# A change to a kernel

A Trainium2 kernel in Tile. Each change is traced through the code before it is run; then its result is given, and at the end why.

## The inputs

From the reference program:

~~~python
D_MODEL = 2048
BATCH = 1
SEQ = 512
DEPTH = 1
PLE_DIM = 256
ATTN_WIDTH = D_MODEL // 2
CONV_WIDTH = D_MODEL - ATTN_WIDTH
HEAD_DIM = 64
N_Q_HEADS = ATTN_WIDTH // HEAD_DIM
N_KV_HEADS = 4
GQA_GROUP = N_Q_HEADS // N_KV_HEADS
KV_WIDTH = N_KV_HEADS * HEAD_DIM
WINDOW = 128
BLOCK = 128
ROT_DIM = HEAD_DIM // 4
ROPE_THETA = 500000.0
CONV_K = 3
CONV_GROUPS = 16
EPS = 1e-6
NEG_INF = -1e30
SEG_WIDTHS = (ATTN_WIDTH, KV_WIDTH, KV_WIDTH, ATTN_WIDTH,
              CONV_WIDTH, CONV_WIDTH, CONV_WIDTH, CONV_WIDTH)
IN_WIDTH = sum(SEG_WIDTHS)
SPLITS = [int(v) for v in np.cumsum(SEG_WIDTHS)[:-1]]
kernel_name = "hymba_swa_sink_shortconv_ple"
_drawn_inputs = setup_inputs
def setup_inputs(seed: int = 0) -> dict:
    key = jax.random.key(seed)
    ks = jax.random.split(key, 16)
    f32 = jnp.float32
    nrm = lambda k, shape, scale: jax.random.normal(k, shape, f32) * scale
    return {
        "x": nrm(ks[0], (BATCH, SEQ, D_MODEL), 1.0),
        "p": nrm(ks[1], (DEPTH, BATCH, SEQ, PLE_DIM), 1.0),
        "norm_gain": 1.0 + nrm(ks[2], (DEPTH, D_MODEL), 0.02),
        "w_in": nrm(ks[3], (DEPTH, D_MODEL, IN_WIDTH), D_MODEL ** -0.5),
        "q_norm_gain": 1.0 + nrm(ks[4], (DEPTH, HEAD_DIM), 0.02),
        "k_norm_gain": 1.0 + nrm(ks[5], (DEPTH, HEAD_DIM), 0.02),
        "attn_sinks": nrm(ks[6], (DEPTH, N_Q_HEADS), 0.5),
        "conv_w": nrm(ks[7], (DEPTH, CONV_K, CONV_WIDTH), CONV_K ** -0.5),
        "w_out": nrm(ks[8], (DEPTH, D_MODEL, D_MODEL), D_MODEL ** -0.5),
        "ple_gate_norm_gain": 1.0 + nrm(ks[9], (DEPTH, D_MODEL), 0.02),
        "w_ple_gate": nrm(ks[10], (DEPTH, D_MODEL, D_MODEL), D_MODEL ** -0.5),
        "b_ple_gate": nrm(ks[11], (DEPTH, D_MODEL), 0.01),
        "w_ple_proj": nrm(ks[12], (DEPTH, PLE_DIM, D_MODEL), PLE_DIM ** -0.5),
        "ple_norm_gain": 1.0 + nrm(ks[13], (DEPTH, D_MODEL), 0.02),
    }
def setup_inputs(seed=0):
    import zlib
    import numpy as np
    out = dict(_drawn_inputs(seed))
    spreads = {}
    factors = {'norm_gain': 3.79,
     'q_norm_gain': 180.33,
     'k_norm_gain': 154.707,
     'attn_sinks': 200.0,
     'ple_gate_norm_gain': 200.0,
     'b_ple_gate': 200.0,
     'ple_norm_gain': 200.0}
    for name, (base, spread) in spreads.items():
        noise = np.random.default_rng([zlib.crc32(name.encode()), seed]).standard_normal(out[name].shape)
        drawn = base * np.exp(spread * noise) if base else spread * noise
        out[name] = __import__('jax').numpy.asarray(drawn.astype(out[name].dtype))
    for name, factor in factors.items():
        out[name] = (out[name] * factor).astype(out[name].dtype)
    return out
~~~

## The kernel

This version passes the check below. Parts that the changes do not touch are left out, as marked.

~~~python
from contextlib import ExitStack
import numpy as np
import concourse.bass as bass
import concourse.tile as tile
from concourse import mybir
from concourse._compat import with_exitstack
F32 = mybir.dt.float32
F32R = mybir.dt.float32r
AF = mybir.ActivationFunctionType
ALU = mybir.AluOpType
E = mybir.EngineType
P = 128
T = 512
D = 2048
KT = D // P
NB = T // P
HD = 64
NH = 16
NKV = 4
ROT = 16
EPS = 1e-6
NEG = -1e30
TQ, TK, TV, TGA, TCB, TCC, TCH, TGC = 0, 8, 10, 12, 20, 28, 36, 44
def f32(ap):
    return ap.bitcast(F32)
@with_exitstack
def hymba_layer(ctx: ExitStack, tc: tile.TileContext, io):
    nc = tc.nc
    PSUM = bass.MemoryType.PSUM
    ctx.enter_context(tc.manual_schedule(engines={E.PE}))
    others = {E.Activation, E.DVE, E.SP, E.Pool}
    const = ctx.enter_context(tc.tile_pool(name="const", bufs=1))
    dram = ctx.enter_context(tc.tile_pool(name="dram", bufs=1, space=bass.MemoryType.DRAM))
    small = ctx.enter_context(tc.tile_pool(name="small", bufs=4))
    hsp = ctx.enter_context(tc.tile_pool(name="hsp", bufs=32, reuse_waits="tile"))
    rowp = ctx.enter_context(tc.tile_pool(name="rowp", bufs=4, side="right", reuse_waits="tile"))
    wx = ctx.enter_context(tc.tile_pool(name="wx", bufs=4, side="right", reuse_waits="tile"))
    spl = ctx.enter_context(tc.tile_pool(name="spl", bufs=3, side="right", reuse_waits="tile"))
    quad = ctx.enter_context(tc.tile_pool(name="quad", bufs=4, side="right", reuse_waits="tile"))
    ps_t = ctx.enter_context(tc.tile_pool(name="ps_t", bufs=2, space=PSUM))
    pools, ps_abc = {"x": wx}, []
    def open_pools(stack):
        def pool(name, bufs, **kw):
            return stack.enter_context(tc.tile_pool(name=name, bufs=bufs, reuse_waits="tile", **kw))
        pools.update(
            y=pool("wy", 4, side="right"), s=pool("ws", 3, side="right"), io=pool("io_p", 4, side="right"),
            fx=pool("fx", 20),
        )
        ps_abc[:] = [pool(f"ps_{i}", 1, space=PSUM, **({"side": "right"} if i == 2 else {})) for i in range(3)]
    def itile(name):
        return pools["io"].tile([P, T], F32, tag="io", name=name)
    def qtile(name):
        return quad.tile([P, 2, T], F32, tag="q", name=name)
    def cload(name, shape):
        t = const.tile(shape, F32, name=name)
        nc.gpsimd.dma_start(t, io[name])
        return t
    tt, stt = nc.vector.tensor_tensor, nc.vector.scalar_tensor_tensor
    groups = [(io["w_mid"], n) for n in range(5)] + [(io["w_out"], n) for n in range(2)] + [(io["w_ple_gate"], n) for n in range(2)]
    NG = len(groups)
    chunks = [(0, 1, 2, 3)] * 5 + [(0, 1, 3, 2), (0, 1, 2, 3), (0, 1, 3, 2), (0, 1, 3, 2)]
    LATE = (5, 7)
# ... lines 63 to 77 left out
    PER = len(steps) // NG
    MIX, GATE = 5 * PER, 7 * PER
    limit = [PER]
    before, after = {}, {}
    def soon(table, s, fn, *args):
        table.setdefault(s, []).append((fn, args))
# ... lines 84 to 93 left out
    SLOTS = {"x": 4, "y": 4, "s": 3}
    summed = set()
    def split_of(g, f, c):
        return at_step[g, f, c] < len(weights)
    def done_with(key):
        g, name, c = key
        last, then = {"x": (7, None), "y": (4, None), "s1": (3, 6), "s0": (2, 4)}[name]
        return split_of(g, last, c) and (then is None or (then, g, c) in summed)
    def load_more(streams="xys"):
        while True:
# ... lines 104 to 113 left out
            t = got[key] = pools[stream].tile([P, 2, T], F32, tag="w", name="w" + key[1])
# ... lines 115 to 121 left out
    def add_block(t, g, r, j, c):
        w, n = groups[g]
        nc.gpsimd.dma_start(t, w[n, r, j, c], accum_op=ALU.add)
    def load_again(g, c):
        w, n = groups[g]
        nc.sync.dma_start(got[g, "x", c], w[n, 0, 1, c])
    at_sum = [0]
    def sums(upto):
        while at_sum[0] <= min(upto, limit[0] - 1):
# ... lines 131 to 133 left out
            if f == 5 and g not in T1_BY_DMA:
                tt(y, y, x, op=ALU.add)
            elif f in (6, 4):
                if not split_of(g, {6: 5, 4: 6}[f], c):
                    return
                tt(y, y, got[g, "s1" if f == 6 else "s0", c], op=ALU.add)
            elif f == 7 and g not in T3_BY_DMA:
                tt(x, y, x, op=ALU.subtract)
            summed.add((f, g, c))
            at_sum[0] += 1
    def new_split():
        return [spl.tile([P, 2, T], F32R, name=name) for name in ("wh", "wl")]
    def halves(h, l, src):
        nc.scalar.copy(h, src)
        tt(l, src, f32(h), op=ALU.subtract)
    def prepare(upto):
        while len(weights) <= min(upto, limit[0] - 1):
            load_more()
            sums(len(weights))
            g, f, c = steps[len(weights)]
            src = got[g, {1: "x", 7: "x", 3: "s1", 2: "s0"}.get(f, "y"), c]
            weights.append(new_split())
            halves(*weights[-1], src)
        load_more()
    psum = {}
    def run_step(s, forms):
# ... lines 160 to 168 left out
        first, last = c == mine[0][2], c == mine[-1][2]
        if start and first:
            if (g, acc) == (NG - 1, "a"):
                ps = [ps_t.tile([P, T], F32, name="pst") for _ in range(2)]
            else:
                ps = ps_abc[("abc".index(acc) + max(g - 1, 0)) % 3].tile([P, 2, T], F32, name="psp")
# ... lines 175 to 179 left out
        def products(t, f=f, c=c, wh=wh, wl=wl, first=first, last=last):
            for i in range(2):
                _, h, l = forms[2 * c + i][f]
                h, l = (a[:, t * P : (t + 1) * P] for a in (h, l))
                for n, (a, w) in enumerate(((h, wh), (l, wh), (h, wl))):
                    nc.tensor.matmul(
                        ps[t], a, w[:, i], start=start and first and i == 0 and n == 0,
                        stop=last and i == 1 and n == 2, skip_group_check=not start,
                    )
# ... lines 189 to 211 left out
    def home_pool(home):
        return pools["fx"] if home == "fx" else homes[home]
    def take_home():
        home = max(room, key=room.get)
        assert room[home] > 0
        room[home] -= 1
        return home
    def spare(name):
        home = take_home()
        t = home_pool(home).tile([P, T], F32, tag=home, name=name)
        homes_of[id(t)] = home, t
        return t
    def let_go(t):
        room[homes_of.pop(id(t))[0]] += 1
    def h_slot(home):
        return home, home_pool(home).tile([P, 2, 2 * P], F32R, tag=home, name="form")
    def form_slot():
        return h_slot(take_home())
    def power(ms, out):
        e = half_neg[:, : int(np.prod(ms.shape[1:]))]
        if len(ms.shape) == 3:
            e = e.rearrange("p (a b) -> p a b", a=ms.shape[1])
        nc.gpsimd.tensor_tensor(out, ms, e, op=ALU.pow)
    def inv_rms(sq, name, ms=None):
        if ms is None:
            ms = small.tile([P, NB], F32, name="ms")
        nc.vector.tensor_reduce(ms, sq, axis=mybir.AxisListType.X, op=ALU.add)
        nc.vector.tensor_scalar(ms, ms, 1.0 / D, EPS, op0=ALU.mult, op1=ALU.add)
        r = const.tile([P, NB], F32, name="r_" + name)
        power(ms, r)
        return r
    def column(r, t, b):
        return r[:, 2 * t + b : 2 * t + b + 1]
    def take(q, g, acc, sign):
        nc.scalar.activation(q, psum[g, acc], AF.Copy, scale=sign)
    def join(q, g, acc, op):
        tt(q, q, psum[g, acc], op=op)
    def quarters(g, qs, s0):
        def first(t, n, acc, sign):
            qs[t, n] = qtile("z")
            take(qs[t, n], g, acc, sign)
        a1 = max(at_step[g, 1, c] for c in range(4))
        soon(before, a1 + 1, first, 0, 0, "a", 1.0)
        soon(before, s0 + 8, first, 1, 1, "b", -1.0)
        soon(before, s0 + 15, first, 0, 1, "a", -1.0)
        soon(after, s0 + 16, lambda: join(qs[0, 1], g, "b", ALU.subtract))
        soon(before, s0 + 21, lambda: join(qs[1, 1], g, "a", ALU.subtract))
        soon(after, s0 + 26, lambda: join(qs[0, 0], g, "c", ALU.add))
    attn_dram, low_dram = ([dram.tile([2 * P, T], F32, name=f"{x}{j}") for j in range(NKV)] for x in "al")
    conv_dram = [dram.tile([P, T], F32, name=f"c{i}") for i in range(4)]
    mix_dram = [dram.tile([P, T], F32, name=f"m{i}") for i in range(8)]
    tap_dram = [dram.tile([T, T], F32, name=f"t{i}") for i in range(3)]
    h_dram = [[dram.tile([P, T], F32, name=f"h{j}{i}") for i in range(4)] for j in range(8)]
    e_dram = [[dram.tile([P, 2, T], F32, name=f"e{t}{n}") for n in range(4)] for t in range(2)]
    esq, x2sq, xsq = (const.tile([P, NB, 4], F32, name=n) for n in ("esq", "x2sq", "xsq"))
    tokens = io["x_tok"].rearrange("b p n -> p b n")
    def part(ap, t, n):
        return ap[:, 2 * t : 2 * t + 2, n * T : (n + 1) * T]
# ... lines 270 to 272 left out
    eps_tok = const.tile([P, NB], F32, name="eps_tok")
    norm_g = const.tile([P, KT], F32, name="norm_gain")
    nc.scalar.dma_start(norm_g, io["norm_gain"])
    half_neg = const.tile([P, 32], F32, name="half_neg")
    nc.vector.memset(half_neg, -0.5)
    zeros = itile("zeros")
    nc.vector.memset(zeros[:, :P], 0.0)
    nc.scalar.activation(half_neg[:, 31:], zeros[:, :1], AF.Copy, bias=-0.5)
    warm_ps = ps_t.tile([P, T], F32, name="pst")
# ... lines 282 to 284 left out
    def load_kv():
        t, c = pools["s"].tile([P, 2, T], F32, tag="w", name="raw"), len(kv_raw)
        xt = qtile("x") if c > 3 else pools["y"].tile([P, 2, T], F32, tag="w", name="x")
        kv_raw.append(t)
        xpair.append(xt)
        for i in range(2):
            nc.sync.dma_start(xt[:, i], io["x"][2 * c + i])
            nc.sync.dma_start(t[:, i], io["w_kv"][c][:, i])
# ... lines 293 to 301 left out
    nsink = const.tile([P, NH], F32, name="nsink")
    nc.gpsimd.tensor_scalar(nsink, sink, -1.0, None, op0=ALU.mult)
    kq_g = const.tile([P, 1], F32, name="kq")
# ... lines 305 to 307 left out
    turns = [const.tile([P, 2, NB, ROT], F32, name=f"turn{i}") for i in range(2)]
    for i in range(2):
        for n in range(2):
            for p in range(2):
                gain = rope_g[:, i, p * half : (p + 1) * half].unsqueeze(1).broadcast_to([P, NB, half])
                nc.gpsimd.tensor_tensor(
                    turns[i][:, n, :, p * half : (p + 1) * half], trig[:, (n + p) % 2], gain, op=ALU.mult
                )
    def rope(z, which, blocks, junk):
        nb, nh = z.shape[1], z.shape[2]
        t = junk("rope")[:, : 2 * nb * nh * ROT].rearrange("p (n b h d) -> p n b h d", n=2, b=nb, h=nh)
        for n in range(2):
            w = turns[which][:, n, blocks].unsqueeze(2).broadcast_to([P, nb, nh, ROT])
            tt(t[:, n], z[:, :, :, :ROT], w, op=ALU.mult)
        tt(z[:, :, :, :half], t[:, 0, :, :, :half], t[:, 0, :, :, half:], op=ALU.subtract)
        tt(z[:, :, :, half:ROT], t[:, 1, :, :, :half], t[:, 1, :, :, half:], op=ALU.add)
    hs, kv_split = [], []
    hq = [{} for _ in range(8)]
    g7 = []
    def split_w(c, i=None):
        if not i:
            kv_split.append(new_split())
        if i is None:
            halves(*kv_split[c], kv_raw[c])
        elif c + i == 0:
            h, l = (w[:, 0] for w in kv_split[0])
            nc.vector.tensor_copy(h, kv_raw[0][:, 0])
            tt(l, kv_raw[0][:, 0], f32(h), op=ALU.subtract)
        else:
            halves(*(w[:, i] for w in kv_split[c]), kv_raw[c][:, i])
    def scale_x(k):
        x = xpair[k // 2][:, k % 2]
        nc.scalar.activation(x, x, AF.Copy, scale=norm_g[:, k : k + 1])
    def split_x(k):
        x, g = xpair[k // 2][:, k % 2], norm_g[:, k : k + 1]
        h, l = (hsp.tile([P, T], F32R, tag="h", name="hs" + n) for n in "hl")
        if k < 4:
            nc.scalar.activation(h, x, AF.Copy, scale=g)
            stt(l, x, g, f32(h), op0=ALU.mult, op1=ALU.subtract)
        else:
            scale_x(k)
            halves(h, l, x)
        hs.append((h, l))
    def quarter_of(j, i, n):
        return xpair[j][:, n, i * 2 * P : (i + 1) * 2 * P]
    def form_sums(j):
        a11, a21, a12, a22 = (quarter_of(j, i, n) for n in range(2) for i in range(2))
        if j % 2 == 0:
            g7.append(itile("g7"))
        tt(a22, a22, a21, op=ALU.subtract)
        tt(g7[j // 2][:, j % 2 * 2 * P : (j % 2 + 1) * 2 * P], a11, a21, op=ALU.subtract)
        stt(a11, a11, -1.0, a22, op0=ALU.mult, op1=ALU.subtract)
        stt(a21, a12, -1.0, a11, op0=ALU.mult, op1=ALU.subtract)
    def flat(t):
        return t.rearrange("p a b -> p (a b)")
    def one_form(j, key, src, i):
        home, s = form_slot()
        halves(s[:, 0], s[:, 1], src)
        hq[j][key] = [home], s[:, 0], s[:, 1]
        nc.gpsimd.dma_start(h_dram[j][i], f32(flat(s)))
    def form5(j):
        one_form(j, 5, quarter_of(j, 1, 1), 0)
    def form63(j):
        (ha, h), (la, l) = form_slot(), form_slot()
        halves(flat(h), flat(l), xpair[j][:, 0])
        hq[j][6], hq[j][3] = ([], h[:, 0], l[:, 0]), ([ha, la], h[:, 1], l[:, 1])
        nc.gpsimd.dma_start(h_dram[j][1], f32(flat(h)))
        nc.gpsimd.dma_start(h_dram[j][2], f32(flat(l)))
    def form7(j):
        one_form(j, 7, g7[j // 2][:, j % 2 * 2 * P : (j % 2 + 1) * 2 * P], 3)
    def of_h(j):
        (h1, l1), (h2, l2) = hs[2 * j], hs[2 * j + 1]
        lo, hi = slice(0, 2 * P), slice(2 * P, T)
        return {1: ([], h1[:, lo], l1[:, lo]), 2: ([], h2[:, lo], l2[:, lo]), 4: ([], h2[:, hi], l2[:, hi])}
    kv_ps = [ps_abc[1 + t // 2] for t in (0, 2)]
    kv_ps = [p.tile([P, 2, T], F32, name="psp") for p in kv_ps]
    for i in range(2):
        split_w(0, i)
        split_x(i)
    for c in range(8):
        if c > 1:
            form63(c - 2) if c - 2 < 6 else None
        if c < 7:
            if c:
                split_w(c + 1)
            for i in range(2):
                if c == 0:
                    split_w(1, i)
                split_x(2 * c + 2 + i)
        else:
            prepare(1)
        if c < 2:
            for i in range(2):
                scale_x(2 * c + i)
        form_sums(c)
        form5(c)
        if c < 5:
            load_kv()
        elif c < 7:
            load_more("xy")
        for i in range(2):
            k = 2 * c + i
            for n, (a, w) in enumerate(((0, 0), (1, 0), (0, 1))):
                for t in range(NB):
                    nc.tensor.matmul(
                        kv_ps[t // 2][:, t % 2], hs[k][a][:, t * P : (t + 1) * P], kv_split[c][w][:, i],
                        start=k == 0 and n == 0, stop=k == KT - 1 and n == 2,
                    )
    for j in range(8):
        hq[j].update(of_h(j))
    kv = [rowp.tile([P, T], F32, tag="rows", name="kv") for _ in range(NB)]
    def k_of(b):
        return kv[b][:, : NKV * HD].rearrange("p (h d) -> p h d", d=HD)
    tok = {}
    qs = {}
    msk = small.tile([P, NB, NKV], F32, name="msk", bufs=1)
    def evict_kv():
        for b in range(NB):
            nc.scalar.copy(kv[b], kv_ps[b // 2][:, b % 2])
    xpart = {}
    def load_xpart(t, n, b=None):
        if b is None:
            xpart[t, n] = qtile("xp")
            nc.sync.dma_start(xpart[t, n], tokens[:, 2 * t : 2 * t + 2, n * T : (n + 1) * T])
        else:
            xpart[t, n, b] = itile("xp")
            nc.sync.dma_start(xpart[t, n, b], io["x_tok"][2 * t + b][:, n * T : (n + 1) * T])
    def square_xpart(t, n):
        for b in range(2):
            z = xpart[t, n][:, b] if (t, n) in xpart else xpart[t, n, b]
            nc.scalar.activation(z, z, AF.Square, accum_out=xsq[:, 2 * t + b, n : n + 1])
    rx2_tok = const.tile([P, NB], F32, name="rx2_tok")
    def token_scale_x():
        ms = small.tile([P, NB], F32, name="ms")
        tok["x"] = inv_rms(xsq, "x", ms)
        nc.vector.tensor_scalar(eps_tok, ms, EPS, None, op0=ALU.mult)
    def token_scale_x2():
        tt(rx2_tok, tok["x"], tok["x"], op=ALU.mult)
    def head_sums(z, out, junk):
        sq = junk.rearrange("p (h d) -> p h d", d=HD)
        nc.scalar.activation(sq, z, AF.Square)
        nc.vector.tensor_reduce(out, sq, axis=mybir.AxisListType.X, op=ALU.add)
    def head_rstd(ms, eps):
        stt(ms, ms, 1.0 / HD, eps.unsqueeze(2).broadcast_to(ms.shape), op0=ALU.mult, op1=ALU.add)
        power(ms, ms)
    def square_k(b):
        head_sums(k_of(b), msk[:, b], itile("sqk")[:, : NKV * HD])
    def scale_k(b):
        tt(k_of(b), k_of(b), msk[:, b].unsqueeze(2).broadcast_to([P, NKV, HD]), op=ALU.mult)
        rope(kv[b][:, : NKV * HD].rearrange("p (o h d) -> p o h d", o=1, d=HD), 1, slice(b, b + 1), mtile)
    def q_of(t, n):
        return qs[t, n].rearrange("p b (h d) -> p b h d", d=HD)
    rq = {}
    def square_q(t, n, b, junk):
        if b == 0:
            rq[t, n] = small.tile([P, 2, 8], F32, name="msq", bufs=4)
        head_sums(q_of(t, n)[:, b], rq[t, n][:, b], junk("sqq"))
    def rstd_q(t, n):
        blocks = slice(2 * t, 2 * t + 2)
        head_rstd(rq[t, n], eps_tok[:, blocks])
    def rope_q(t, n):
        rope(q_of(t, n), 0, slice(2 * t, 2 * t + 2), mtile)
    quarters(0, qs, 0)
    soon(after, 0, evict_kv)
    soon(after, 5, form63, 6)
    soon(after, 6, form63, 7)
    for j, s in enumerate((6, 6, 7, 7, 9, 9, 10, 10)):
        soon(after, s, form7, j)
    jobs = [io["w_in"][TCC, 0], io["w_ple_proj"][0], io["w_in"][TCC, 1], io["w_ple_proj"][1],
            io["w_in"][TCH, 0], io["w_ple_proj"][2], io["w_ple_proj"][3], io["w_in"][TCH, 1]]
    for i in range(1, 4):
        jobs += [io["w_in"][t + i, c] for t in (TCC, TCH) for c in range(2)]
    raws, splits, job = {}, {}, [0]
    def blocks_of(t):
        return t.rearrange("p a (b c) -> p (a b) c", c=P)
    def fetch(upto):
        for j in range(len(raws), min(upto + 1, len(jobs))):
            raws[j] = wx.tile([P, 2, T], F32, tag="w", name="raw")
            nc.sync.dma_start(blocks_of(raws[j]), jobs[j])
    def want(upto):
        fetch(upto + 2)
        for j in range(len(splits), min(upto + 1, len(jobs))):
            splits[j] = new_split()
            halves(*splits[j], raws[j])
    def next_job(ahead=1):
        want(job[0] + ahead)
        job[0] += 1
        return splits[job[0] - 1]
    for i, (load, square) in enumerate(((7, 11), (7, 12), (11, 14), (12, 16))):
        soon(after, load, load_xpart, 0, i)
        soon(after, square, square_xpart, 0, i)
    for i, (load, square) in enumerate(((11, 15), (12, 16), (15, 19), (16, 20))):
        for b in range(2):
            soon(after, load, load_xpart, 1, i, b)
        soon(after, square, square_xpart, 1, i)
    for b in range(NB):
        soon(after, 20 + b // 2, square_k, b)
    soon(after, 21, token_scale_x)
    soon(after, 22, token_scale_x2)
    soon(after, 21, lambda: head_rstd(msk, eps_tok))
    for t in range(2):
        for b in range(2):
            soon(after, 21 + t + b, square_q, t, 1, b, itile)
        soon(after, 23 + t, rstd_q, t, 1)
    r_dram = dram.tile([NB, P], F32, name="rows_r")
    soon(after, 23, lambda: nc.gpsimd.dma_start(r_dram.rearrange("b p -> p b"), rx2_tok))
    ptile = []
    def load_p():
        ptile.append(wx.tile([P, 2, T], F32, tag="w", name="pt"))
        nc.sync.dma_start(ptile[0], io["p"].rearrange("k p t -> p k t"))
    soon(after, 23, lambda: fetch(0))
    soon(after, 23, load_p)
    soon(after, 24, lambda: fetch(2))
    soon(after, 26, lambda: want(0))
    for s in range(PER):
        run_step(s, hq)
    assert not after and not before
    qs[1, 0] = qtile("z")
    take(qs[1, 0], 0, "a", 1.0)
    room.update(h=0, rows=0, fx=0)
    first_part.close()
    head.close()
    second = ExitStack()
    kk = second.enter_context(tc.tile_pool(name="kk", bufs=4, reuse_waits="tile"))
    vvp = second.enter_context(tc.tile_pool(name="vvp", bufs=1, reuse_waits="tile"))
    ap = second.enter_context(tc.tile_pool(name="ap", bufs=2, reuse_waits="tile"))
    misc = second.enter_context(tc.tile_pool(name="misc", bufs=10, side="right", reuse_waits="tile"))
    pe = second.enter_context(tc.tile_pool(name="pe", bufs=1, side="right", reuse_waits="tile"))
    cw = second.enter_context(tc.tile_pool(name="cw", bufs=2, side="right", reuse_waits="tile"))
    ps_s = second.enter_context(tc.tile_pool(name="ps_s", bufs=2, space=PSUM, reuse_waits="tile"))
    ps_g = second.enter_context(tc.tile_pool(name="ps_g", bufs=2, space=PSUM, reuse_waits="tile"))
    ps_o = second.enter_context(tc.tile_pool(name="ps_o", bufs=1, space=PSUM, side="right", reuse_waits="tile"))
    ps_m = second.enter_context(tc.tile_pool(name="ps_m", bufs=1, space=PSUM, side="right", reuse_waits="tile"))
    def mtile(name):
        return misc.tile([P, T], F32, tag="m", name=name)
    later = []
    clock = [0]
    def at(when, fn):
        later.append((when, len(later), fn))
    def tick():
        clock[0] += 1
        for item in sorted(x for x in later if x[0] <= clock[0]):
            later.remove(item)
            item[2]()
    def flush():
        while later:
            tick()
    def gemm_tile(ps, mids=None):
        for k in range(KT):
            if mids and k in mids:
                mids[k]()
            if k % 8 == 0:
                wh, wl = (blocks_of(w) for w in next_job())
            ah, al = hs[k]
            for n, (w, a) in enumerate(((wh, ah), (wh, al), (wl, ah))):
                nc.tensor.matmul(ps, w[:, k % 8], a, start=k == 0 and n == 0, stop=k == KT - 1 and n == 2)
            if k % 2:
                tick()
        return ps
    pts = [pe.tile([P, 2, T], F32R, name="pts" + x) for x in "hl"]
    halves(*pts, ptile[0])
    for b in range(NB):
        scale_k(b)
    for t in range(2):
        rope_q(t, 1)
        for b in range(2):
            at(9 + 2 * t + b, lambda t=t, b=b: square_q(t, 0, b, mtile))
        at(11 + 2 * t, lambda t=t: rstd_q(t, 0))
        at(14 + 3 * t, lambda t=t: rope_q(t, 0))
    mask = cw.tile([P, P], F32, name="mask", bufs=1)
    nc.gpsimd.dma_start(mask, io["mask"])
    is_prev = mask.bitcast(mybir.dt.uint32).unsqueeze(1).broadcast_to([P, 2, P])
    vv = vvp.tile([P, NB, NKV, 2, HD], F32R, name="vv")
    vd = vvp.tile([P, NB - 1, NKV, 2, HD], F32R, name="vd")
    khh, kll, both_k = [None] * NKV, [None] * NKV, [None] * NKV
    rx2 = mtile("rx2")
    nc.sync.dma_start(rx2, r_dram.rearrange("(o b) p -> o (b p)", o=1).broadcast_to([P, T]))
    def make_k(t):
        kr = mtile("kr")
        pb = ps_m.tile([P, T], F32, name="psm")
        for b in range(NB):
            nc.tensor.transpose(pb[:, b * P : (b + 1) * P], kv[b][:, t * P : (t + 1) * P], ident)
        nc.scalar.activation(kr, pb, AF.Copy, scale=kq_g)
        for hf in range(2):
            j = 2 * t + hf
            own, oth = slice(hf * HD, hf * HD + HD), slice((1 - hf) * HD, (1 - hf) * HD + HD)
            both_k[j] = kk.tile([P, 2, T], F32R, tag="k", name="khl")
            khh[j], kll[j] = both_k[j][:, 0], both_k[j][:, 1]
            nc.scalar.copy(khh[j][own], kr[own])
            nc.scalar.copy(khh[j][oth], kr[own])
            tt(kll[j][own], kr[own], f32(khh[j][own]), op=ALU.subtract)
            tt(kll[j][oth], kr[own], f32(khh[j][own]), op=ALU.subtract)
    def make_v():
        for b in range(NB):
            src = kv[b][:, NKV * HD :].rearrange("p (h d) -> p h d", d=HD)
            hi, r = vv[:, b, :, 0], tok["x"][:, b : b + 1]
            nc.scalar.activation(hi, src, AF.Copy, scale=r)
            stt(vv[:, b, :, 1], src, r, f32(hi), op0=ALU.mult, op1=ALU.subtract)
    def make_vd():
        def of(b):
            return kv[b][:, NKV * HD :].rearrange("p (h d) -> p h d", d=HD), tok["x"][:, b : b + 1]
        for b in range(NB - 1):
            d = mtile("vd")[:, : NKV * HD].rearrange("p (h d) -> p h d", d=HD)
            (prev, r_prev), (own, r_own) = of(b), of(b + 1)
            nc.scalar.activation(d, own, AF.Copy, scale=r_own)
            stt(d, prev, r_prev, d, op0=ALU.mult, op1=ALU.subtract)
            nc.scalar.copy(vd[:, b, :, 0], d)
            tt(vd[:, b, :, 1], d, f32(vd[:, b, :, 0]), op=ALU.subtract)
    at(4, lambda: make_k(1))
    at(6, make_v)
    at(7, lambda: make_k(0))
    at(8, make_vd)
    rs = const.tile([P, NB, NH], F32, name="rs")
    negms = small.tile([P, NB, NH], F32, name="negms", bufs=1)
    pad = small.tile([P, 32], F32, name="pad", bufs=1)
    def turn_q(j, t):
        pt = ps_m.tile([P, T], F32, name="psm")
        for b in range(2):
            for f in range(2):
                s = j % 2 * 2 * P + f * P
                i = 2 * b + f
                nc.tensor.transpose(pt[:, i * P : (i + 1) * P], qs[t, j // 2][:, b, s : s + P], ident)
        st, st2 = (rowp.tile([P, T], F32R, tag="rows", name="st") for _ in range(2))
        low = misc.tile([P, T], F32R, tag="m", name="low")
        halves(st, low, pt)
        nc.gpsimd.dma_start(st2[:HD], st[HD:])
        nc.gpsimd.dma_start(st2[HD:], low[HD:])
        turned[j, t, 0], turned[j, t, 1] = st, st2
        return lambda: nc.gpsimd.dma_start(st[HD:], low[:HD])
    turned = {}
    def attention(j, n, when):
        cell = {}
        def scores():
            sc = [ps_s.tile([P, 2, 2 * P], F32, name="pss") for _ in range(2)]
            ks = slice((n - 1) * P, (n + 1) * P)
            for r in range(4):
                i = 2 * (n % 2) + r // 2
                q = turned[j, n // 2, r % 2][:, i * P : (i + 1) * P]
                out = sc[r // 2][:, r % 2]
                if n:
                    nc.tensor.matmul(out, q, khh[j][:, ks], start=True, stop=False)
                    nc.tensor.matmul(out, q, kll[j][:, ks], start=False, stop=True)
                else:
                    nc.tensor.matmul(out, q, both_k[j][:, :, :P], start=True, stop=True)
            t = ap.tile([P, 4, P], F32, name="prob", bufs=3)
            here = (slice(None), n, slice(4 * j, 4 * j + 4))
            negm, sums = negms[here], rs[here]
            r_q = rq[n // 2, j // 2][:, n % 2, 4 * (j % 2) : 4 * (j % 2) + 4]
            if n:
                for i in range(2):
                    both = t[:, 2 * i : 2 * i + 2]
                    nc.vector.tensor_copy(both, sc[i][:, :, P:])
                    nc.vector.copy_predicated(both, is_prev, sc[i][:, :, :P])
                nc.vector.tensor_reduce(negm, t, axis=mybir.AxisListType.X, op=ALU.max)
            else:
                for i in range(2):
                    high = t[:, 2 * i : 2 * i + 2]
                    nc.vector.tensor_copy(high, sc[i][:, :, :P])
                    tt(high, sc[i][:, :, P:], high, op=ALU.add)
                for r in range(4):
                    nc.vector.tensor_tensor_reduce(
                        t[:, r], t[:, r], mask, 1.0, NEG, ALU.add, ALU.max, negm[:, r : r + 1])
            tt(negm, negm, r_q, op=ALU.mult)
            stt(negm, negm, -1.0, nsink[:, 4 * j : 4 * j + 4], op0=ALU.mult, op1=ALU.min)
            for r in range(4):
                nc.scalar.activation(
                    t[:, r], t[:, r], AF.Exp, scale=r_q[:, r : r + 1], bias=negm[:, r : r + 1],
                    accum_out=sums[:, r : r + 1],
                )
            cell["t"] = t
        def turn():
            pt = ps_t.tile([P, T], F32, name="pst")
            for r in range(4):
                nc.tensor.transpose(pt[:, r * P : (r + 1) * P], cell["t"][:, r], ident)
            h, l = (ap.tile([P, T], F32R, name=x, bufs=1) for x in ("pth", "ptl"))
            halves(h, l, pt)
            cell["pt"] = [(vv[:, n, j], h), (vv[:, n, j], l)]
            if n:
                for src, name in ((h, "pph"), (l, "ppl")):
                    x = ap.tile([P, T], F32R, name=name, bufs=1)
                    nc.gpsimd.affine_select(
                        x, src, pattern=[[0, 4], [-1, P]], compare_op=ALU.is_gt, fill=0.0,
                        base=0, channel_multiplier=1,
                    )
                    cell["pt"].append((vd[:, n - 1, j], x))
        def values():
            po = ps_o.tile([P, 4, P], F32, name="pso")
            for i, (w, x) in enumerate(cell["pt"]):
                w = w.rearrange("p s d -> p (s d)")
                nc.tensor.matmul(po, w, x, start=i == 0, stop=i == len(cell["pt"]) - 1)
            up = mtile("up").rearrange("p (r t) -> p r t", t=P)
            nc.scalar.copy(up, po)
            for i, x in enumerate((attn_dram, low_dram)):
                rows = x[j].rearrange("(r d) (n t) -> d r n t", d=HD, n=NB)[:, :, n]
                nc.gpsimd.dma_start(rows, up[i * HD : (i + 1) * HD])
        if n % 2 == 0:
            at(when - 5, lambda: cell.update(last=turn_q(j, n // 2)))
            at(when - 4, lambda: cell["last"]())
        at(when, scores)
        at(when + 5, turn)
        at(when + 8, values)
    pgs = []
    def load_pg(n):
        pgs.append(mtile("pg"))
        nc.sync.dma_start(pgs[n], io["ple_norm_gain"][:, n * T : (n + 1) * T])
    def e_block(n):
        pg = pgs[n]
        if n < 3:
            load_pg(n + 1)
        ws = next_job()
        banks = [flat(ps_s.tile([P, 2, 2 * P], F32, name="pss")) for _ in range(2)]
        banks += [ps_t.tile([P, T], F32, name="pst") for _ in range(2)]
        def take_e(t):
            e = mtile("e")
            nc.scalar.activation(e, banks[t], AF.Square, accum_out=esq[:, t, n : n + 1])
            e = mtile("e")
            tt(e, banks[t], pg, op=ALU.mult)
            nc.gpsimd.dma_start(e_dram[t // 2][n][:, t % 2], e)
        for t in range(NB):
            for k in range(2):
                h, l = (a[:, k, t * P : (t + 1) * P] for a in pts)
                for i, (a, w) in enumerate(((h, ws[0]), (l, ws[0]), (h, ws[1]))):
                    nc.tensor.matmul(banks[t], a, w[:, k], start=k == 0 and i == 0, stop=k == 1 and i == 2)
            for i in (t,):
                take_e(i)
    load_pg(0)
    order = [(j, n) for j in (2, 3, 0, 1) for n in range(NB)]
    for u, (j, n) in enumerate(order):
        attention(j, n, 13 + 35 * u // 15)
    mids = {0: {8: lambda: e_block(0)}, 1: {k: lambda n=n: e_block(n) for n, k in ((1, 0), (2, 4), (3, 8))}}
    for i in range(4):
        ps = gemm_tile(ps_g.tile([P, T], F32, name="psg"), mids.get(2 * i))
        zc = mtile("zc") if i < 3 else rowp.tile([P, T], F32, tag="rows", name="zc")
        tt(zc, ps, rx2, op=ALU.mult)
        if i == 3:
            break
        ps = gemm_tile(ps_g.tile([P, T], F32, name="psg"), mids.get(2 * i + 1))
        u = cw.tile([P, T + HD], F32, name="u", bufs=1)
        nc.gpsimd.memset(u[:, 0:2], 0.0)
        tt(u[:, 2 : T + 2], ps, zc, op=ALU.mult)
        y = mtile("yconv")
        nc.scalar.activation(y, u[:, 0:T], AF.Copy, scale=convw[:, 0, i : i + 1])
        for s in (1, 2):
            stt(y, u[:, s : s + T], convw[:, s, i : i + 1], y, op0=ALU.mult, op1=ALU.add)
        nc.gpsimd.dma_start(conv_dram[i], y)
    flush()
    for n in range(NB):
        tt(negms[:, n], negms[:, n], sink, op=ALU.add)
    nc.scalar.activation(negms, negms, AF.Exp)
    tt(rs, rs, negms, op=ALU.add)
    nc.vector.reciprocal(rs, rs)
    r_e = inv_rms(esq, "e")
    second.close()
    ctx.enter_context(tc.manual_schedule(engines=others))
    open_pools(ctx)
    limit[0] = len(steps)
    fetch(len(jobs))
    def make_forms(raw, tmp, slot, drop, move=None):
        out, g, left = {}, {}, {"raw0": 3, "raw1": 3, "57": 3, "63": 1}
        def block(i, j):
            return raw[j][:, i * 2 * P : (i + 1) * 2 * P]
        def used(*names):
            for n in names:
                left[n] -= 1
                if not left[n]:
                    drop(raw[int(n[3])] if n.startswith("raw") else g[n])
        def one(key, src):
            home, s = slot()
            halves(s[:, 0], s[:, 1], src)
            out[key] = [home], s[:, 0], s[:, 1]
        def two(keys, src):
            (ha, h), (la, l) = slot(), slot()
            halves(flat(h), flat(l), src)
            for i, key in enumerate(keys):
                out[key] = [ha, la] if i else [], h[:, i], l[:, i]
        def g57():
            g["57"] = tmp()
            tt(g["57"][:, : 2 * P], block(1, 1), block(1, 0), op=ALU.subtract)
            tt(g["57"][:, 2 * P :], block(0, 0), block(1, 0), op=ALU.subtract)
            used("raw0", "raw1")
        def g63():
            g["63"] = tmp()
            g6, g3 = g["63"][:, : 2 * P], g["63"][:, 2 * P :]
            stt(g6, block(0, 0), -1.0, g["57"][:, : 2 * P], op0=ALU.mult, op1=ALU.subtract)
            stt(g3, block(0, 1), -1.0, g6, op0=ALU.mult, op1=ALU.subtract)
            used("raw0", "raw1", "57")
        def f1():
            one(1, block(0, 0))
            used("raw0")
        def f5():
            one(5, g["57"][:, : 2 * P])
            used("57")
        def f7():
            one(7, g["57"][:, 2 * P :])
            used("57")
        def f63():
            two((6, 3), g["63"])
            used("63")
        def f24():
            src = raw[1]
            if move is not None:
                src = move()
                nc.scalar.copy(src, raw[1])
                used("raw1")
            two((2, 4), src)
            if move is None:
                used("raw1")
        return out, {"g57": g57, "g63": g63, "1": f1, "5": f5, "63": f63, "7": f7, "24": f24}
    def new_pair(into, j, move=False):
        raw = [spare("raw") for _ in range(2)]
        into[j], work = make_forms(raw, lambda: spare("g"), form_slot, drop=let_go, move=(lambda: itile("g")) if move else None)
        pairs[id(into), j] = raw, work
    def pieces(into, j, names):
        for n in names.split():
            pairs[id(into), j][1].pop(n)()
    def turn(j, quads, evict):
        for i in range(2):
            pt = ps_t.tile([P, 4, P], F32, name="pst")
            f = (2 * j + i) % 4
            for b in range(4):
                nc.tensor.transpose(pt[:, b], quads[b // 2][:, b % 2, f * P : (f + 1) * P], ident)
            evict(i, pt.rearrange("p b t -> p (b t)"))
    def silu(q, t, src=None):
        for b in range(2):
            nc.scalar.activation(q[:, b], (q if src is None else src)[:, b], AF.Silu, scale=column(tok["x"], t, b))
    def square_group(g):
        s0, q = g * PER, {}
        quarters(g, q, s0)
        def times(t, src):
            for b in range(2):
                stt(q[t, 0][:, b], src()[:, b], column(rx2_tok, t, b), q[t, 1][:, b], op0=ALU.mult, op1=ALU.mult)
        def last():
            q[1, 0] = qtile("z")
            times(1, lambda: psum[g, "a"])
        taps = []
        def load_taps():
            for i in range(3):
                taps.append(itile("tap"))
                nc.sync.dma_start(taps[i], io["conv_rows"][i])
        def tap(i, t, home):
            out = q[home]
            tt(out, q[t, 0], taps[i].unsqueeze(1).broadcast_to([P, 2, T]), op=ALU.mult)
            nc.gpsimd.dma_start(part(tap_dram[i].rearrange("(b p) n -> p b n", p=P), t, 0), out)
        soon(after, s0 + 24, load_taps)
        soon(after, s0 + 27, times, 0, lambda: q[0, 0])
        soon(after, s0 + 28, last)
        for i, t, home, s in (
            (2, 0, (0, 1), 27), (1, 0, (1, 1), 28), (0, 0, (0, 0), 29),
            (2, 1, (0, 1), 32), (1, 1, (0, 1), 36), (0, 1, (1, 0), 37),
        ):
            soon(after, s0 + s, tap, i, t, home)
    def conv_group(g):
        s0, q, yc = g * PER, {}, []
        quarters(g, q, s0)
        soon(after, s0 + 17, lambda: silu(q[0, 1], 0))
        soon(after, s0 + 21, lambda: silu(q[1, 1], 1))
        def times(t, src):
            for b in range(2):
                stt(q[t, 0][:, b], src()[:, b], column(tok["x"], t, b), q[t, 1][:, b], op0=ALU.mult, op1=ALU.mult)
        def last():
            q[1, 0] = qtile("z")
            times(1, lambda: psum[g, "a"])
        if g == 2:
            def load_y(i):
                yc.append(itile("yc"))
                nc.sync.dma_start(yc[i], conv_dram[i])
            def evict(i, pt):
                tt(yc[i], pt, yc[i], op=ALU.mult)
                return yc[i]
            for i in range(4):
                soon(after, s0 + 24, load_y, i)
        else:
            def load_tap(i, b):
                n, rows = 2 - i, tap_dram[i]
                if n == 0:
                    yc.append(itile("yc"))
                    nc.sync.dma_start(yc[b], rows[b * P : (b + 1) * P])
                else:
                    p = n if b == 0 else 0
                    nc.gpsimd.dma_start(yc[b][p:], rows[b * P + p - n : (b + 1) * P - n], accum_op=ALU.add)
            def times_y(t):
                for b in range(2):
                    z = q[t, 1][:, b]
                    tt(z, z, yc[2 * t + b], op=ALU.mult)
            def evict(i, pt):
                m = itile("m")
                nc.scalar.copy(m, pt)
                return m
# ... lines 896 to 900 left out
        def store(j, i, pt):
            nc.gpsimd.dma_start(mix_dram[4 * g - 8 + 2 * j + i], evict(2 * j + i, pt))
# ... lines 903 to 907 left out
    def load_raw(j, src):
        new_pair(mixf, j, move=j == 4)
        for i in range(2):
            nc.sync.dma_start(pairs[id(mixf), j][0][i], src[(2 * j + i) % 8])
    def add_low(j):
        nc.gpsimd.dma_start(attn_dram[j], low_dram[j], accum_op=ALU.add, max_dma_last_dim=T)
    for j in range(NKV):
        soon(after, 2 * PER + 4 + 5 * j, add_low, j)
    attn_tiles = [attn_dram[i // 2][i % 2 * P : (i % 2 + 1) * P] for i in range(8)]
    def attn_group(g):
        s0, q = g * PER, {}
        quarters(g, q, s0)
        def normalise(t, n, b, h):
            for i in range(4 * h, 4 * h + 4):
                z = q[t, n][:, b, i * HD : (i + 1) * HD]
                nc.scalar.activation(z, z, AF.Copy, scale=rs[:, 2 * t + b, 8 * n + i : 8 * n + i + 1])
        def normalise_wide(t, n, h):
            z = q[t, n][:, :, 4 * h * HD : 4 * (h + 1) * HD].rearrange("p b (h d) -> p b h d", d=HD)
            r = rs[:, 2 * t : 2 * t + 2, 8 * n + 4 * h : 8 * n + 4 * h + 4]
            tt(z, z, r.unsqueeze(3).broadcast_to([P, 2, 4, HD]), op=ALU.mult)
        def last():
            q[1, 0] = qtile("z")
            silu(q[1, 0], 1, psum[g, "a"])
            for h in range(2):
                normalise_wide(1, 0, h)
        def times(j):
            raw = pairs[id(mixf), j][0]
            turn(j, [q[t, (j - 4) // 2] for t in range(2)], lambda i, pt: tt(raw[i], pt, raw[i], op=ALU.mult))
# ... lines 936 to 964 left out
    x2_dram = [[dram.tile([P, 2, T], F32, name=f"x2{t}{n}") for n in range(4)] for t in range(2)]
    x2q = {}
    def out_group(g):
        s0, first = g * PER, 2 * (g - 5)
        def new(t, n):
            x2q[t, first + n] = qtile("x2")
            return x2q[t, first + n]
        def take(t, n, acc, sign):
            nc.scalar.activation(new(t, n), psum[g, acc], AF.Copy, scale=sign)
        def join(t, n, acc, op):
            q = x2q[t, first + n]
            tt(q, q, psum[g, acc], op=op)
        def add_x(t, n):
            nc.gpsimd.dma_start(x2q[t, first + n], part(tokens, t, first + n), accum_op=ALU.add)
        def load_x(t, n):
            nc.sync.dma_start(new(t, n), part(tokens, t, first + n))
        def done(t, n):
            x = x2q[t, first + n]
            for b in range(2):
                nc.scalar.activation(
                    itile("junk"), x[:, b], AF.Square, accum_out=x2sq[:, 2 * t + b, first + n : first + n + 1]
                )
            nc.gpsimd.dma_start(x2_dram[t][first + n], x)
        a1 = max(at_step[g, 1, c] for c in range(4))
        soon(before, a1 + 1, take, 0, 0, "a", 1.0)
        soon(after, s0 + 15, add_x, 0, 0)
# ... lines 991 to 998 left out
        soon(after, s0 + 22, done, 0, 1)
        soon(after, s0 + 26, join, 0, 0, "c", ALU.add)
        soon(after, s0 + 28, join, 1, 0, "a", ALU.add)
        soon(after, s0 + 28, done, 0, 0)
        soon(after, s0 + 29, done, 1, 0)
    gatef = {}
    def reload(t, n):
        x2q[t, n] = qtile("x2")
        nc.sync.dma_start(x2q[t, n], x2_dram[t][n])
    def turn_x2(j):
        new_pair(gatef, j, move=j == 4)
        raw = pairs[id(gatef), j][0]
        turn(j, [x2q[t, j // 2] for t in range(2)], lambda i, pt: nc.scalar.activation(
            raw[i], pt, AF.Copy, scale=gate_g[:, 2 * j + i : 2 * j + i + 1]))
# ... lines 1013 to 1029 left out
    def token_scale():
        r_2.append(inv_rms(x2sq, "x2"))
        n_2.append(const.tile([P, NB], F32, name="nr_x2"))
        nc.gpsimd.tensor_scalar(n_2[0], r_2[0], -1.0, None, op0=ALU.mult)
        over_r2.append(eps_tok)
        nc.vector.reciprocal(over_r2[0], r_2[0])
    soon(after, s2 + 3, token_scale)
    out = io["out"].rearrange("b p n -> p b n")
    def gate_group(g):
        s0 = g * PER
        q, ext = {}, {}
        def load_b(tile=itile):
            ext["b"] = tile("gb")
            nc.sync.dma_start(ext["b"], io["b_ple_gate"][2 * (g - 7)][:, 0])
        def take(t, n, acc, r):
            q[t, n] = qtile("z")
            for b in range(2):
                nc.scalar.activation(q[t, n][:, b], psum[g, acc][b], AF.Copy, scale=column(r[0], t, b))
        def add_b(t, n):
            nc.gpsimd.dma_start(q[t, n], io["b_ple_gate"][2 * (g - 7) + n], accum_op=ALU.add)
        def join(t, n, acc, r):
            z = q[t, n]
            for b in range(2):
                stt(z[:, b], psum[g, acc][b], column(r[0], t, b), z[:, b], op0=ALU.mult, op1=ALU.add)
        def whole(t, n, b):
            stt(q[t, n][:, b], psum[g, "a"][b], column(r_2[0], t, b), ext["b"], op0=ALU.mult, op1=ALU.add)
        def bias_first():
            ps = psum[g, "a"][1]
            stt(ps, ext["b"], column(over_r2[0], 1, 1), ps, op0=ALU.mult, op1=ALU.add)
        def load_e(t, n, tile=itile):
            ext[t, n] = [tile("e") for _ in range(2)]
            for b in range(2):
                nc.sync.dma_start(ext[t, n][b], e_dram[t][2 * (g - 7) + n][:, b])
        def sigmoid(t, n):
            nc.scalar.activation(q[t, n], q[t, n], AF.Sigmoid)
        def times_e(t, n, b, cols=slice(0, T)):
            z = q[t, n]
            stt(z[:, b, cols], z[:, b, cols], column(r_e, t, b), ext[t, n][b][:, cols], op0=ALU.mult, op1=ALU.mult)
        def add_x2(t, n):
            nc.gpsimd.dma_start(q[t, n], x2_dram[t][2 * (g - 7) + n], accum_op=ALU.add)
        def store(t, n):
            engine = nc.gpsimd if g == 7 else nc.sync
            engine.dma_start(part(out, t, 2 * (g - 7) + n), q[t, n])
        def finish(t, n, s):
            soon(after, s, sigmoid, t, n)
            for b in range(2):
                soon(after, s + 1, times_e, t, n, b)
            soon(after, s + 1, add_x2, t, n)
            soon(after, s + 5, store, t, n)
        a1 = max(at_step[g, 1, c] for c in range(4))
        soon(before, a1 + 1, take, 0, 0, "a", r_2)
        soon(after, s0 + 15, add_b, 0, 0)
# ... lines 1082 to 1091 left out
        def new_z():
            q[1, 0] = qtile("z")
# ... lines 1094 to 1104 left out
        def load_x2(t, n):
            ext["x2", t, n] = [spare("xb") for _ in range(2)]
            for b in range(2):
                nc.sync.dma_start(ext["x2", t, n][b], x2_dram[t][2 + n][:, b])
        def finish_part(t, n, b, cols=slice(0, T)):
            z = q[t, n][:, b, cols]
            times_e(t, n, b, cols)
            tt(z, z, ext["x2", t, n][b][:, cols], op=ALU.add)
            nc.sync.dma_start(part(out, t, 2 + n)[:, b, cols], z)
        def begin_part(b):
            z = q[0, 0][:, b]
            nc.scalar.activation(z, z, AF.Sigmoid)
        def last_block():
            cols = [slice(h * T // 2, (h + 1) * T // 2) for h in range(2)]
            for c in cols:
                nc.scalar.activation(
                    q[1, 0][:, 1, c], psum[g, "a"][1][:, c], AF.Sigmoid, scale=column(r_2[0], 1, 1))
            for c in cols:
                finish_part(1, 0, 1, c)
        def first_block():
            new_z()
            whole(1, 0, 0)
            nc.scalar.activation(q[1, 0][:, 0], q[1, 0][:, 0], AF.Sigmoid)
            finish_part(0, 0, 1)
            finish_part(1, 0, 0)
# ... lines 1130 to 1153 left out
    ps = ps_t.tile([P, T], F32, name="pst")
# ... lines 1155 to 1163 left out
    u, y = itile("u"), rowp.tile([P, T], F32, tag="rows", name="yconv")
    def last_conv():
        tt(u, ps, zc, op=ALU.mult)
        nc.vector.tensor_scalar(y, u, convw[:, 2, 3:4], None, op0=ALU.mult)
        for s in (1, 0):
            n = 2 - s
            stt(y[:, n:], u[:, : T - n], convw[:, s, 3:4], y[:, n:], op0=ALU.mult, op1=ALU.add)
        nc.gpsimd.dma_start(conv_dram[3], y)
    soon(after, PER + 3, last_conv)
# ... lines 1173 to 1202 left out
def _layout(inputs):
    a = {k: np.asarray(v) for k, v in inputs.items()}
    def ktiles(w):
        k, n = w.shape
        w = w.reshape(2, k // 256, P, n // P, P).transpose(3, 0, 2, 1, 4)
        return np.ascontiguousarray(w).reshape(n // P, 2, P, k // 256, P)
    def blocks(w):
        w = w.reshape(4, 2, 2, P, -1, 2, 512).transpose(4, 2, 5, 0, 3, 1, 6)
        return np.ascontiguousarray(w)
    def columns(*starts):
        return np.concatenate([a["w_in"][0][:, t * P : t * P + 512] for t in starts], axis=1)
    def cols(v):
        return np.ascontiguousarray(v.reshape(-1, P).T)
# ... lines 1216 to 1225 left out
    return {
# ... lines 1227 to 1238 left out
        "ple_gate_norm_gain": cols(a["ple_gate_norm_gain"][0]),
        "b_ple_gate": np.ascontiguousarray(np.broadcast_to(a["b_ple_gate"][0].reshape(4, 1, 1, T), (4, P, 2, T))),
        "ple_norm_gain": np.tile(a["ple_norm_gain"][0], (P, 1)),
        "rope_gain": np.tile(gains[None, :, :ROT], (P, 1, 1)),
        "kq_gain": np.ascontiguousarray(np.tile(plain, (1, 2)).T),
        "trig": np.ascontiguousarray(trig).astype(np.float32),
        "attn_sinks": np.tile(a["attn_sinks"], (P, 1)),
        "conv_rows": np.ascontiguousarray(np.broadcast_to(a["conv_w"][0][:, None, 512:], (3, P, 512))),
        "conv_w": np.ascontiguousarray(a["conv_w"][0].reshape(3, 8, P).transpose(2, 0, 1)),
        "mask": np.where(ki <= qi, 0.0, NEG).astype(np.float32),
        "ident": np.eye(P, dtype=np.float32),
    }
def build(arrays):
    import concourse.bacc as bacc
    nc = bacc.Bacc("TRN2", target_bir_lowering=False, num_devices=1)
    io = {
        n: nc.dram_tensor(f"in_{n}", v.shape, mybir.dt.from_np(v.dtype), kind="ExternalInput").ap()
        for n, v in arrays.items()
    }
    io["out"] = nc.dram_tensor("out_t", (NB, P, D), F32, kind="ExternalOutput").ap()
    with tile.TileContext(nc) as tc:
        hymba_layer(tc, io)
    return nc
def kernel(**inputs):
    from concourse.bass_utils import run_bass_kernel_spmd
    arrays = _layout(inputs)
    nc = build(arrays)
    r = run_bass_kernel_spmd(nc, [{f"in_{n}": v for n, v in arrays.items()}], core_ids=[0])
    return r.results[0]["out_t"].reshape(1, T, D)
~~~

## The check

Each version is built for the chip and then run in the instruction-level simulator with its race detector on. The run must end, and the outputs must be finite and agree with the reference within bounds. A version can fail by a data race, a semaphore race, a deadlock, NaN or inf, wrong values, a read of memory that it has not written, or a refusal by the build. The simulator fills memory that was never written with NaN and refuses most reads of bytes that still belong to an earlier tile. Tile gives a tile its slot at its first write; tiles of one tag take their slots in the order in which the code first writes them, while other ready work may be reordered; a deadlock over slots is found when the kernel is built.

## Change 1, to the kernel above

~~~diff
--- before.py
+++ after.py
@@ -576,6 +576,7 @@
         at(14 + 3 * t, lambda t=t: rope_q(t, 0))
     mask = cw.tile([P, P], F32, name="mask", bufs=1)
     nc.gpsimd.dma_start(mask, io["mask"])
+    own_mask = mask.unsqueeze(1).broadcast_to([P, 2, P])
     is_prev = mask.bitcast(mybir.dt.uint32).unsqueeze(1).broadcast_to([P, 2, P])
     vv = vvp.tile([P, NB, NKV, 2, HD], F32R, name="vv")
     vd = vvp.tile([P, NB - 1, NKV, 2, HD], F32R, name="vd")
@@ -661,12 +662,10 @@
                 nc.vector.tensor_reduce(negm, t, axis=mybir.AxisListType.X, op=ALU.max)
             else:
                 for i in range(2):
-                    high = t[:, 2 * i : 2 * i + 2]
-                    nc.vector.tensor_copy(high, sc[i][:, :, :P])
-                    tt(high, sc[i][:, :, P:], high, op=ALU.add)
+                    tt(t[:, 2 * i : 2 * i + 2], sc[i][:, :, :P], own_mask, op=ALU.add)
                 for r in range(4):
                     nc.vector.tensor_tensor_reduce(
-                        t[:, r], t[:, r], mask, 1.0, NEG, ALU.add, ALU.max, negm[:, r : r + 1])
+                        t[:, r], sc[r // 2][:, r % 2, P:], t[:, r], 1.0, NEG, ALU.add, ALU.max, negm[:, r : r + 1])
             tt(negm, negm, r_q, op=ALU.mult)
             stt(negm, negm, -1.0, nsink[:, 4 * j : 4 * j + 4], op0=ALU.mult, op1=ALU.min)
             for r in range(4):
~~~

### Trace

1. Hunks in order.
   - Hunk 1 adds `own_mask`, a [P, 2, P] view of `mask` with a stride-0 middle dim. It makes no tile, tag or instruction.
   - Hunk 2, in the `n == 0` branch of `scores`, drops per i one `tensor_copy` of `sc[i][:, :, :P]` and one `tt` reading `sc[i][:, :, P:]`. One `tt` from `sc[i][:, :, :P]` plus `own_mask` into `t[:, 2*i : 2*i+2]` replaces them.
   - The four `tensor_tensor_reduce` now take `sc[r // 2][:, r % 2, P:]` and `t[:, r]` instead of `t[:, r]` and `mask`.

2. What does each half of `sc` hold? For n = 0, `nc.tensor.matmul(out, q, both_k[j][:, :, :P], start=True, stop=True)` streams [P, 2, P], 256 columns. Columns 0:128 are q times k-high and 128:256 are q times k-low. r = 0 and 1 fill `sc[0]`, r = 2 and 3 fill `sc[1]`; 2·256·4 = 2048 bytes, one bank each. Each r is one closed group on its own columns, so clearing written-bits for r = 1 does not alter r = 0's data. Every byte read is written.

3. Indices by hand. i = 0 writes t[:, 0:2] from `sc[0]`, heads 0 and 1. r = 0 reads `sc[0][:, 0, 128:]` with t[:, 0], r = 1 reads `sc[0][:, 1, 128:]`, r = 2 reads `sc[1][:, 0, 128:]` and r = 3 reads `sc[1][:, 1, 128:]`. Both operands and the output are [P, P]. The pairing matches `out = sc[r // 2][:, r % 2]`.

4. Does the arithmetic change? Before: (low + high) + mask. Now: low + (high + mask). With mask 0.0, high + 0.0 is high, and the sum is the same fp32 add. With mask -1e30, fp32 spacing there is about 1e23, far above any score even with gains near 180 and 155, so both orders give -1e30. There is no overflow. The max still starts from NEG with scale 1.0, so `negm` and the Exp inputs keep their values.

5. Are the operands legal? The `tt` has one PSUM input and one SBUF input, and so has each reduce. The Trainium skill's PSUM page allows a Vector instruction at most one tensor input from PSUM; both forms meet it. Outputs are fp32 in SBUF, and all starts are at partition 0. The stride-0 middle dim is an input dim after the partition dim, as with `taps[i].unsqueeze(1).broadcast_to([P, 2, T])`.

6. Does the in-place reduce damage its input? The output `t[:, r]` is exactly the second input, same start and step, so each element is read before its own place is written. There is no shifted overlap. fp32 two-tensor work has no two-port mode by the Trainium skill's VectorE page, so no half-split traversal arises.

7. Who writes `mask` before the new `tt`? `nc.gpsimd.dma_start(mask, io["mask"])` is traced before any `scores`, and `own_mask` views that same tile. Tile records the read after write, so the `tt` gets the DMA wait. The tile has `bufs=1` and a single allocation under its name in `cw`.

8. Waits removed with the copy: it carried the PE-to-DVE wait and the first write of `t`. The new `tt` carries both: it reads both r regions of its bank and writes `t` first. The reduce for r follows the `tt` through `t[:, r]`, and its own read of `sc` is tracked as well. DVE read-after-write on `t` therefore does not rest on queue order alone.

9. Can the later release of `ps_s` close a cycle? `sc` is now held through the reduces. For `sc[0]` the last reader is r = 1, for `sc[1]` r = 3. These need `t`, which has three slots and was already needed by the removed copy, plus `negms`, whose earlier users are DVE and Exp work on prior scores. None needs a later PE instruction. The next `scores` or `e_block` matmul on PE simply waits for them.

10. Could a PE write meet the new PSUM read in one bank? The next writer of that slot is a new `pss` tile, and it waits for the old tile's readers, now including the reduces. Matmuls for the other `sc` tile hit another bank. ScalarE does not read `sc`.

11. Branch n > 0 is untouched and still uses `is_prev`. No pool grows, so no space sum is needed.

12. Weighing: no fault was met. The riskiest new access is the reduce's PSUM read of `sc[r // 2][:, r % 2, P:]` written back over `t[:, r]`. It is closed by the single `both_k` matmul that fills those columns and by the identical in/out view. The forecast is a pass, with small doubt over the builder's treatment of the new reduce operands.

Verdict before the run: it passes the check (chance of passing: 95 in 100).

### Result

The version passed the check. It also gave the right result on a Trainium2 chip.

## Why change 1 passed

A near version was refused by the build:

~~~text
AssertionError: tensor_tensor: in0 and in1 cannot both be in PSUM; an instruction reads at most one non-scalar input from PSUM (copy one to SBUF first)
  line 742, in hymba_layer: ps = gemm_tile(ps_g.tile([P, T], F32, name="psg"), mids.get(2 * i + 1))
  line 565, in gemm_tile: tick()
  line 551, in tick: item[2]()
  line 664, in scores: tt(t[:, 2 * i : 2 * i + 2], sc[i][:, :, :P], sc[i][:, :, P:], op=ALU.add)
~~~

From that version to this one:

~~~diff
--- before.py
+++ after.py
@@ -577,4 +577,5 @@
     mask = cw.tile([P, P], F32, name="mask", bufs=1)
     nc.gpsimd.dma_start(mask, io["mask"])
+    own_mask = mask.unsqueeze(1).broadcast_to([P, 2, P])
     is_prev = mask.bitcast(mybir.dt.uint32).unsqueeze(1).broadcast_to([P, 2, P])
     vv = vvp.tile([P, NB, NKV, 2, HD], F32R, name="vv")
@@ -662,8 +663,8 @@
             else:
                 for i in range(2):
-                    tt(t[:, 2 * i : 2 * i + 2], sc[i][:, :, :P], sc[i][:, :, P:], op=ALU.add)
+                    tt(t[:, 2 * i : 2 * i + 2], sc[i][:, :, :P], own_mask, op=ALU.add)
                 for r in range(4):
                     nc.vector.tensor_tensor_reduce(
-                        t[:, r], t[:, r], mask, 1.0, NEG, ALU.add, ALU.max, negm[:, r : r + 1])
+                        t[:, r], sc[r // 2][:, r % 2, P:], t[:, r], 1.0, NEG, ALU.add, ALU.max, negm[:, r : r + 1])
             tt(negm, negm, r_q, op=ALU.mult)
             stt(negm, negm, -1.0, nsink[:, 4 * j : 4 * j + 4], op0=ALU.mult, op1=ALU.min)
~~~

The scores for block 0 arrive in two halves of one PSUM tile: `both_k[j][:, :, :P]` puts the high-key product in `sc[i][:, :, :P]` and the low-key product in `sc[i][:, :, P:]`. Dropping the `tensor_copy` invites adding the halves directly, and there the change could most easily have broken. The near version did so with `tt(t[:, 2 * i : 2 * i + 2], sc[i][:, :, :P], sc[i][:, :, P:], op=ALU.add)`, and the build refused it: "in0 and in1 cannot both be in PSUM".

This version pairs each PSUM half with an SBUF operand. `tt(..., sc[i][:, :, :P], own_mask, op=ALU.add)` forms high plus mask, and the reduce adds `sc[r // 2][:, r % 2, P:]` to `t[:, r]`. All three terms still enter once before the max. Only the order of addition differs: where the mask is 0.0 the sum is the same, and at -1e30 the scores are far below half an fp32 step.

The rule comes from the message and from the Trainium skill's PSUM page, which says that a second PSUM tensor input reads as zeros without an error. On the chip the near form would therefore likely lose the low-key term; not run.

The trace in hindsight. The forecast was right. Step 5 decided it, by counting one PSUM input in the `tt` and one in each reduce; step 4 closed the changed order of addition and step 3 the head pairing. The pass settles the doubt in step 12 over the builder's treatment of the new reduce operands, and the chip's right result supports the in-place output of step 6, whose claim that each element is read before its place is written was reasoned rather than taken from a stated rule. Steps 7 to 10 rested partly on Tile's tracking of tile accesses; the pass agrees with them.

To carry over. When a change removes a PSUM-to-SBUF copy ahead of Vector arithmetic, count the PSUM tensor inputs of each instruction that takes over its work, and check that every term is still added once to the right head's columns.
